# A change to a kernel

A Trainium2 kernel in raw Bass for eight cores. Each change is traced through the code before it is run; then its result is given, and at the end why.

## The inputs

From the reference program:

~~~python
D_MODEL = 1024
BATCH = 8
SEQ = 4096
DEPTH = 1
RET_HEADS = 4
RET_DK = 128
RET_DV = 256
RET_CHUNK = 128
DIFF_HEADS = 4
DIFF_DK = 128
DIFF_DV = 256
Q_BLOCK = 128
ROPE_THETA = 10000.0
N_GROUPS = 4
EXPERTS_PER_GROUP = 8
N_EXPERTS = 32
TOP_K = 2
D_EXPERT = 512
MOE_BLOCK = 128
EPS = 1e-6
RET_V = 1024
DIFF_V = 1024
IN_OFFSETS = (512, 1024, 2048, 3072, 4096, 5120, 6144, 7168)
D_IN = 8192
def setup_inputs(seed: int = 0) -> dict:
    key = jax.random.key(seed)
    ks = jax.random.split(key, 24)
    f32 = jnp.float32
    D = D_MODEL
    def nrm(k, shape, scale):
        return jax.random.normal(k, shape, f32) * scale
    return {
        "x": nrm(ks[0], (BATCH, SEQ, D), 1.0),
        "c": nrm(ks[1], (BATCH, D), 1.0),
        "positions": jnp.broadcast_to(jnp.arange(SEQ, dtype=jnp.int32)[None, :], (BATCH, SEQ)),
        "w_ada": nrm(ks[2], (DEPTH, D, 6 * D), D ** -0.5),
        "b_ada": nrm(ks[3], (DEPTH, 6 * D), 0.02),
        "norm_mix": 1.0 + nrm(ks[4], (DEPTH, D), 0.02),
        "w_in": nrm(ks[5], (DEPTH, D, D_IN), D ** -0.5),
        "w_ret_o": nrm(ks[6], (DEPTH, RET_V, D), RET_V ** -0.5),
        "w_diff_o": nrm(ks[7], (DEPTH, DIFF_V, D), DIFF_V ** -0.5),
        "lam_q1": nrm(ks[8], (DEPTH, DIFF_DK), 0.1),
        "lam_k1": nrm(ks[9], (DEPTH, DIFF_DK), 0.1),
        "lam_q2": nrm(ks[10], (DEPTH, DIFF_DK), 0.1),
        "lam_k2": nrm(ks[11], (DEPTH, DIFF_DK), 0.1),
        "diff_norm": 1.0 + nrm(ks[12], (DEPTH, DIFF_DV), 0.02),
        "w_out": nrm(ks[13], (DEPTH, D, D), D ** -0.5),
        "norm_ffn": 1.0 + nrm(ks[14], (DEPTH, D), 0.02),
        "w_router_group": nrm(ks[15], (DEPTH, D, N_GROUPS), D ** -0.5),
        "b_router_group": nrm(ks[16], (DEPTH, N_GROUPS), 0.01),
        "w_router_expert": nrm(ks[17], (DEPTH, D, N_GROUPS * EXPERTS_PER_GROUP), D ** -0.5),
        "b_router_expert": nrm(ks[18], (DEPTH, N_GROUPS * EXPERTS_PER_GROUP), 0.01),
        "w_exp_gate": nrm(ks[19], (DEPTH, N_EXPERTS, D, D_EXPERT), D ** -0.5),
        "w_exp_up": nrm(ks[20], (DEPTH, N_EXPERTS, D, D_EXPERT), D ** -0.5),
        "w_exp_down": nrm(ks[21], (DEPTH, N_EXPERTS, D_EXPERT, D), D_EXPERT ** -0.5),
        "norm_final": 1.0 + nrm(ks[22], (D,), 0.02),
    }
~~~

## The kernel

This version passes the check below. Parts that the changes do not touch are left out, as marked.

~~~python
import math
from contextlib import ExitStack
import numpy as np
import ml_dtypes
import concourse.bass as bass
import concourse.mybir as mybir
from concourse.bass_utils import run_bass_kernel_spmd
F32 = mybir.dt.float32
BF16 = mybir.dt.bfloat16
I32 = mybir.dt.int32
AF = mybir.ActivationFunctionType
ALU = mybir.AluOpType
AX = mybir.AxisListType
S_LEN = 4096
D = 1024
NT = 32
NG = 8
# ... lines 18 to 20 left out
N_EXP = 32
D_EXP = 512
RB = 128
NL = 5
LB = -(-((2 * S_LEN + N_EXP * (RB - 1)) // RB) // NL)
NBLK = NL * LB
# ... lines 27 to 70 left out
def declare(nc):
# ... lines 72 to 102 left out
    d.hT = dscr("hT_d", [128, 8, S_LEN], BF16)
    d.roT = dscr("roT_d", [128, 8, S_LEN], BF16)
    d.doT = dscr("doT_d", [128, 8, S_LEN], BF16)
# ... lines 106 to 114 left out
class Alloc:
# ... lines 116 to 119 left out
    def sb(self, shape, dt, name):
        Alloc.count += 1
        return self.stack.enter_context(self.nc.sbuf_tensor(name + "_%d" % Alloc.count, list(shape), dt))
# ... lines 123 to 125 left out
    def sem(self, name):
        return self.stack.enter_context(self.nc.semaphore(name))
class Sems:
# ... lines 129 to 131 left out
    def sem(self, name):
        self.held.append(self.nc.alloc_semaphore(name=name))
        return self.held[-1]
    def sems(self, name, n):
        return [self.sem(name + "%d" % i) for i in range(n)]
# ... lines 137 to 143 left out
def convert(e, d, d_wb, i):
    dst, src = [(d.wb_eg, d.w_eg), (d.wb_eu, d.w_eu), (d.wb_ed, d.w_ed)][i // N_EXP]
    r = i % N_EXP
    e.dma_start(out=dst[r * 128:(r + 1) * 128, :], in_=src[r * 128:(r + 1) * 128, :]).then_inc(d_wb, 16)
def rstd_dve(e, ss, n, sem):
    return e.tensor_scalar(out=ss[:], in0=ss[:], scalar1=1.0 / n, scalar2=EPS, op0=ALU.mult, op1=ALU.add).then_inc(sem, 1)
def load_wd(e, d, w, h, sem):
    w = w[:].rearrange("p (k n) -> p k n", k=8)
    for i, c0 in enumerate((3072, 4096, 5120)):
        e.dma_start(out=w[:, :, i * 256:(i + 1) * 256], in_=d.w_in_v[:, :, c0 + h * 256:c0 + (h + 1) * 256]).then_inc(sem, 16)
def load_wc(e, d, t):
    for (r, src) in [(t.r4, d.w_ret_o), (t.r3, d.w_diff_o)]:
        e.dma_start(out=r[:].rearrange("p (k n) -> p k n", k=8), in_=src.rearrange("(kc p) n -> p kc n", p=128)).then_inc(t.d_wc, 16)
    for (r, k0, k1) in [(t.r0, 0, 3), (t.r1, 3, 6), (t.r2, 6, 8)]:
        e.dma_start(out=r[:].rearrange("p (k n) -> p k n", n=2048), in_=d.w_in_v[:, k0:k1, 6144:8192]).then_inc(t.d_wc, 16)
def rope_sems(q, p):
    s = Names()
    s.sw, s.t1, s.t2, s.rp = (q.sem(p + x) for x in ("swap", "t1", "t2", "rope"))
    return s
def stage_ret(nc, d, t):
    cdecay = CONSTS["_cdecay"]
    U = 4 * NG
    with ExitStack() as ph:
# ... lines 167 to 169 left out
        s_sq, s_ms, s_rt, s_xnv, s_xnp = (q.sem("s_n" + x) for x in ("sq", "ms", "rt", "xnv", "xnp"))
        s_nt, s_nea, s_nev = q.sem("s_ntr"), q.sem("s_nea"), q.sem("s_nev")
        s_pj, s_ev, rs = q.sem("s_rproj"), q.sem("s_revac"), rope_sems(q, "s_r")
        s_S, s_PT, s_KT, s_ktc, s_KV, s_U, s_sb = (q.sem("s_" + x) for x in ("S", "PT", "KT", "ktc", "KV", "U", "sb"))
        s_O, s_osq, s_oms, s_ort, s_on, s_tr, s_ro, s_mh = (q.sem("s_" + x) for x in ("O", "osq", "oms", "ort", "on", "rtr", "ro", "mhalf"))
        d_c, d_k, d_pos, d_ada = q.sem("d_c"), q.sem("d_k"), q.sems("d_pos", 2), q.sems("d_ada", 3)
        s_cv, s_ca, s_sl, s_md, s_mv, s_tb, s_ts = (q.sem("s_" + x) for x in ("cvtV", "cvtA", "silu", "mod", "modT", "table", "sin"))
# ... lines 177 to 191 left out
        hg = [a.sb([128, 8, 512], BF16, "hg%d" % i) for i in range(2)]
# ... lines 193 to 226 left out
        def wait_bank(e, u, k):
            x = 8 * u + k - 3
            if x >= 0:
                w, j = divmod(x, 8)
                if j in (2, 4):
                    e.wait_ge(rs.t2, 2 * w + j // 2)
# ... lines 233 to 235 left out
        with nc.Block() as block:
            @block.sync
            def sp(e):
                def load_x(i):
                    if i >= 3:
                        wait_xn(e, i - 3)
                    e.dma_start(out=xt[i % 3][:], in_=d.x[i * 128:(i + 1) * 128, :]).then_inc(d_x[i % 3], 16)
# ... lines 243 to 249 left out
                for i in range(5):
                    load_x(i)
                    load_ada(i + 3)
                for i in range(5, 8):
                    load_x(i)
                for u in range(U + 4):
                    if u % 4 == 1 and u // 4 + 2 < NG:
# ... lines 257 to 259 left out
                    if u % 4 == 0 and u < U:
                        g = u // 4
                        wait_rounds(e, 4 * g + 4)
                        e.dma_start(out=d.hT[:, :, g * 512:(g + 1) * 512], in_=hg[g % 2][:]).then_inc(d_hst[g % 2], 16)
                    if u + 8 < NT:
                        load_x(u + 8)
                    if u >= 4:
# ... lines 267 to 269 left out
                        e.dma_start(out=d.roT[:, 2 * h:2 * h + 2, g * 512:(g + 1) * 512], in_=ro[v % 2][:]).then_inc(d_ro[v % 2], 16)
                for i in range(2):
                    e.wait_ge(d_ro[i], 16 * U // 2)
                    e.wait_ge(d_hst[i], 16 * NG // 2)
            @block.gpsimd
            def pool(e):
# ... lines 276 to 318 left out
                for u in range(U + 2):
# ... lines 320 to 329 left out
                    if u < N_CVR:
                        convert(e, d, t.d_wb, u)
                    if u == N_CVR:
                        load_wd(e, d, t.r0, 0, t.d_wd0)
            @block.tensor
            def pe(e):
                def proj(u, k):
                    g, h = divmod(u, 4)
                    x = hg[g % 2]
# ... lines 339 to 351 left out
                def swap(u, i):
                    p = wait_bank(e, u, (2, 4)[i])
                    e.wait_ge(s_ev, 6 * u + i + 1)
                    e.matmul(p[:], lhsT=t.swapm[:], rhs=qsb[i][:], start=True, stop=True).then_inc(rs.sw, 1)
                def scores(v):
                    e.wait_ge(rs.rp, 2 * v + 2)
# ... lines 358 to 454 left out
            def act(e):
# ... lines 456 to 462 left out
                def round_(r):
# ... lines 464 to 467 left out
                    for k in range(2):
                        c = 2 * p + k
                        ins = e.activation(out=hg[g % 2][:, c, :], in_=pKN[:, k, :], func=AF.Identity,
                                           bias=t.modT[:, c:c + 1], scale=t.A1[:, c:c + 1])
                    ins.then_inc(s_nea, 1)
                def half(u, i):
                    p = pA[(8 * u + i) % 3]
                    e.wait_ge(s_pj, 6 * u + i + 1)
                    if u >= 1:
                        e.wait_ge(rs.sw, 2 * u + i - 1)
                        e.wait_ge(rs.t1, 2 * u + i - 1)
# ... lines 479 to 506 left out
                def table(g, k):
                    e.wait_ge(s_tb, 10 * g + 5 * k + 5)
                    dst = (t.sinT, t.cosT)[k][:, g * 512:(g + 1) * 512]
                    if k == 0:
                        e.activation(out=dst, in_=red[0], func=AF.Sin, scale=t.vec[:, 1:2]).then_inc(s_ts, 1)
                    else:
                        e.activation(out=dst, in_=red[1], func=AF.Sin).then_inc(s_ts, 1)
# ... lines 514 to 520 left out
                for (dst, src) in [(t.ident, d.k_ident_bf), (t.swapm, d.k_swap), (t.tri, d.k_tri), (t.aj, d.k_aj),
                                   (t.epsx, d.k_epsx), (bT, d.bT)]:
                    e.dma_start(out=dst[:], in_=src).then_inc(d_k, 16)
# ... lines 524 to 537 left out
                for u in range(U + 2):
# ... lines 539 to 559 left out
                    if u % 4 < 2 and u // 4 + 1 < NG:
                        table(u // 4 + 1, u % 4)
            @block.vector
            def dve(e):
# ... lines 564 to 566 left out
                def round_(r):
# ... lines 568 to 571 left out
                    for k in range(2):
                        c = 2 * p + k
                        ins = e.tensor_scalar(out=hg[g % 2][:, c, :], in0=pKN[:, k, :], scalar1=t.A1[:, c:c + 1],
                                              scalar2=t.modT[:, c:c + 1], op0=ALU.mult, op1=ALU.add)
                    ins.then_inc(s_nev, 1)
                def rope(u, i):
# ... lines 578 to 583 left out
                    if u >= 1:
                        e.wait_ge(rs.rp, r - 1)
                    e.tensor_tensor(out=t1[i][:], in0=qsb[i][:], in1=t.cosT[:, sl], op=ALU.mult).then_inc(rs.t1, 1)
                    e.wait_ge(rs.sw, r + 1)
                    e.tensor_tensor(out=t2[i][:], in0=p[:], in1=t.sinT[:, sl], op=ALU.mult).then_inc(rs.t2, 1)
                    e.wait_ge(rs.t2, r + 1)
                    e.wait_ge(rs.t1, r + 1)
# ... lines 591 to 594 left out
                    dst = rqT[u % 3] if i == 0 else rkT[u % 2]
                    e.tensor_tensor(out=dst[:], in0=t1[i][:], in1=t2[i][:], op=ALU.add).then_inc(rs.rp, 1)
# ... lines 597 to 678 left out
                for u in range(U + 3):
# ... lines 680 to 697 left out
                    if u % 4 < 2 and u // 4 + 1 < NG:
                        table(u // 4 + 1, u % 4)
        q.close()
def stage_diff(nc, d, t):
    with ExitStack() as ph:
        a = Alloc(nc, ph)
        q = Sems(nc)
        d_w, d_h, d_do = q.sems("d_wd", 2), q.sems("d_hd", 2), q.sems("d_do", 2)
        s_pj, s_ev, rs = q.sem("s_dproj"), q.sem("s_devac"), rope_sems(q, "s_d")
        s_sc, s_ex, s_tri, s_pv, s_o, s_oA, s_oV, s_one = (
            q.sem("s_" + x) for x in ("sc", "ex", "tri", "pv", "oend", "oA", "oV", "dvone"))
        s_c, s_e1, s_e2, s_e3, s_l, s_e4, s_e5 = (q.sem("s_epi" + x) for x in ("c", "a", "sq", "ms", "ln", "rt", "don"))
        s_dt, s_dc = q.sem("s_dtr"), q.sem("s_dcopy")
        W = [r[:].rearrange("p (k n) -> p k n", k=8) for r in (t.r0, t.r1)]
        hTg = [t.r3[:, i * 4096:(i + 1) * 4096].rearrange("p (k n) -> p k n", k=8) for i in range(2)]
# ... lines 713 to 716 left out
        doT = [a.sb([128, 2, 512], BF16, "doT%d" % i) for i in range(2)]
# ... lines 718 to 725 left out
        osb = [a.sb([128, 2, 2, 257], F32, "osb%d" % i) for i in range(2)]
        rl = [a.sb([128, 2, 2], F32, "rl%d" % i) for i in range(2)]
        a1 = [a.sb([128, 256], F32, "a1_%d" % i) for i in range(2)]
        a2 = [a.sb([128, 2, 256], F32, "a2_%d" % i) for i in range(2)]
        ass = [a.sb([128, 2], F32, "ass%d" % i) for i in range(2)]
        ajk = t.free
        d_ad, d_bb, d_cl = q.sems("d_adr", 2), q.sems("d_bbr", 2), q.sem("d_lamn")
        s_cb, s_m2, s_m2v, s_lam, s_lex = (q.sem("s_" + x) for x in ("scolb", "modr", "modrv", "lam", "lamexp"))
        scolb = a.sb([128, 8, 128], BF16, "scolb")
        wad = [t.r4[:, i * 4096:(i + 1) * 4096].rearrange("p (k n) -> p k n", k=8) for i in range(2)]
        bb = [a.sb([128, 512], F32, "bbr%d" % i) for i in range(2)]
        nff = t.nfb
        lamt = a2[0][:].rearrange("p a (b x) -> p (a b) x", b=2)
        lprod = a1[0][:].rearrange("p (a x) -> p a x", a=2)
        lsum = a.sb([128, 2], F32, "lsum")
        dest = [t.g1b, t.B2b, t.A2b, t.g2b]
        w_ada_v = d.w_ada.rearrange("(kc p) n -> p kc n", p=128)
        def mod_piece(h, g):
            return 4 * h + g // 2 if h < 2 and g % 2 == 1 else None
        NQ = S_LEN // 256
        first = [sum(i + 1 for i in range(qg)) for qg in range(NQ + 1)]
        NP = first[NQ]
        pairs = [(qg, m) for qg in range(NQ) for m in range(qg + 1)]
        sc_scale = 128.0 ** -0.5
        def epi_at(qg, m):
            done = min(m, 4)
            return range(done, 5) if m == qg else ([m] if m < 5 else [])
# ... lines 753 to 758 stand in the diff
                e.dma_start(out=nff[:], in_=d.aux[0:1, 7 * D:8 * D].partition_broadcast(128)).then_inc(d_cl, 16)
                for G in range(4 * NG):
                    g = G % NG
                    c = mod_piece(G // NG, g)
                    if c is not None:
                        if c >= 2:
                            e.wait_ge(s_m2v, c - 1)
                        o = 2 * D + c * 512
# ... lines 767 to 773 stand in the diff
                def store(h, g):
                    G = h * NG + g
                    e.wait_ge(s_dc, 4 * (G + 1))
                    e.dma_start(out=d.doT[:, 2 * h:2 * h + 2, g * 512:(g + 1) * 512], in_=doT[G % 2][:]).then_inc(d_do[G % 2], 16)
                def load_ada(c):
                    if c < 8:
                        if c >= 2:
# ... lines 781 to 786 stand in the diff
                    if h + 1 < 4:
                        if h >= 1:
                            e.wait_ge(s_pj, 48 * h)
                        load_wd(e, d, (t.r0, t.r1)[(h + 1) % 2], h + 1, d_w[(h + 1) % 2])
                    for g in range(NG):
                        if h >= 1:
                            store(h - 1, g)
                        c = mod_piece(h, g)
                        if c is not None:
                            load_ada(c + 2)
                    if h < 4:
                        if h == 3:
                            e.wait_ge(s_m2, 8)
                            e.wait_ge(s_pj, 192)
                            e.wait_ge(rs.rp, 128)
                            load_wc(e, d, t)
                        for k in range(N_CVH[h]):
                            e.wait_ge(s_sc, NP * h + (10 if h < 3 else 5) * k + 1)
                            convert(e, d, t.d_wb, N_CVR + sum(N_CVH[:h]) + k)
                for i in range(2):
                    e.wait_ge(d_do[i], 16 * 4 * NG // 2)
            @block.tensor
            def pe(e):
                def proj(h, g, i):
                    G = h * NG + g
                    s = G * 6 + i
                    p, w, x = pS[s % 4 // 2][:, s % 2, :], W[h % 2], hTg[G % 2]
                    if i == 0:
                        e.wait_ge(d_h[G % 2], 16 * (G // 2 + 1))
                    if s == 0:
                        e.wait_ge(t.d_wd0, 48)
# ... lines 818 to 832 left out
                def swap(h, g, i):
                    r = (h * NG + g) * 4 + i
                    e.wait_ge(s_ev, (h * NG + g) * 6 + i + 1)
# ... lines 836 to 839 left out
                    else:
                        e.wait_ge(rs.t2, r - 1)
                    e.matmul(psw[r % 2][:], lhsT=t.swapm[:], rhs=qsb[r % 2][:], start=True, stop=True).then_inc(rs.sw, 1)
                def turn(h, b):
                    E = h * NT + b
# ... lines 845 to 855 left out
                def score(h, n):
# ... lines 857 to 862 left out
                    if m == 0:
                        e.wait_ge(rs.rp, 32 * h + 4 * (qg // 2 + 1))
# ... lines 865 to 878 left out
                def pv(h, n):
# ... lines 880 to 885 left out
                    if n == 0:
                        e.wait_ge(rs.t2, 32 * (h + 1))
# ... lines 888 to 919 left out
                for h in range(5):
                    for g in range(NG):
# ... lines 922 to 942 left out
            def act(e):
# ... lines 944 to 978 left out
                for h in range(4):
                    for g in range(NG):
                        G = h * NG + g
                        for i in range(6):
                            s = G * 6 + i
                            p = pS[s % 4 // 2][:, s % 2, :]
                            e.wait_ge(s_pj, s + 1)
                            if i < 4:
                                r = G * 4 + i
                                if r >= 2:
                                    e.wait_ge(rs.sw, r - 1)
                                    e.wait_ge(rs.t1, r - 1)
# ... lines 991 to 1013 left out
            def dve(e):
                def rope(h, g, i):
                    G = h * NG + g
                    r = G * 4 + i
                    sl = slice(g * 512, (g + 1) * 512)
                    x1, x2 = t1[r % 2], t2[r % 2]
                    e.wait_ge(s_ev, G * 6 + i + 1)
                    if r >= 2:
                        e.wait_ge(rs.rp, r - 1)
                    e.tensor_tensor(out=x1[:], in0=qsb[r % 2][:], in1=t.cosT[:, sl], op=ALU.mult).then_inc(rs.t1, 1)
                    e.wait_ge(rs.sw, r + 1)
                    e.tensor_tensor(out=x2[:], in0=psw[r % 2][:], in1=t.sinT[:, sl], op=ALU.mult).then_inc(rs.t2, 1)
                    e.wait_ge(rs.t2, r + 1)
                    if g == 0 and h > 0:
                        e.wait_ge(s_sc, NP * h)
                    dst = (dqT if i < 2 else dkT)[:, i % 2, sl]
                    e.tensor_tensor(out=dst, in0=x1[:], in1=x2[:], op=ALU.add).then_inc(rs.rp, 1)
                def copy_out(h, b):
                    E = h * NT + b
                    G, k = divmod(E, 4)
                    e.wait_ge(s_dt, E + 1)
                    if k == 0 and G >= 2:
                        e.wait_ge(d_do[G % 2], 16 * (G // 2))
                    e.tensor_copy(doT[G % 2][:, :, k * 128:(k + 1) * 128], pdt[b % 2][:, :, 0:128]).then_inc(s_dc, 1)
# ... lines 1038 to 1097 left out
                for h in range(5):
                    for g in range(NG):
# ... lines 1100 to 1106 left out
                        if c is not None:
                            mod(c)
                    if h == 4:
                        break
                    for n in range(NP):
                        qg, m = pairs[n]
                        Q = h * NQ + qg
                        P = h * NP + n
                        if m == qg:
                            mask(Q, P, 0)
                            mask(Q, P, 1)
                            if Q >= 2:
                                e.wait_ge(s_e1, 2 * (Q - 1))
                            for (qb, c) in [(0, 0), (0, 1), (1, 0)]:
                                e.wait_ge(s_o, 2 * Q + 1 + qb)
                                e.tensor_copy(osb[Q % 2][:, qb, c, :], pO[qb][c][:, 0:257]).then_inc(s_oV, 1)
                        if qg > 0:
                            for k in epi_at(qg, m):
                                epi(Q - 1, k)
                    for k in range(5):
                        epi(h * NQ + NQ - 1, k)
        q.close()
def stage_gate(nc, d, t):
    with ExitStack() as ph:
        a = Alloc(nc, ph)
        q = Sems(nc)
        d_wo, d_k, d_in, d_m = q.sem("d_wo"), q.sem("d_ko"), q.sems("d_gin", 2), q.sems("d_mst", 2)
# ... lines 1134 to 1142 stand in the diff
        m1 = [a.sb([128, 512], F32, "m1%d" % i) for i in range(2)]
        m2 = [a.sb([128, 512], F32, "m2%d" % i) for i in range(2)]
# ... lines 1145 to 1150 stand in the diff
                    e.wait_ge(s_mm, it + 1)
                    if n == 0 and g >= 2:
                        e.wait_ge(d_m[g % 2], 16 * (g // 2))
                    e.tensor_tensor(out=mg[g % 2][:, n, :], in0=m1[it % 2][:], in1=m2[it % 2][:], op=ALU.add).then_inc(s_mg, 1)
                    if it % 2 == 0 and it // 2 < N_CVG:
                        convert(e, d, t.d_wb, N_CVT - N_CVG + it // 2)
                    if n == 7:
                        e.wait_ge(s_mg, it + 1)
                        e.dma_start(out=d.mT[:, :, g * 512:(g + 1) * 512], in_=mg[g % 2][:]).then_inc(d_m[g % 2], 16)
                for i in range(2):
                    e.wait_ge(d_m[i], 16 * NG // 2)
            @block.sync
            def sp(e):
                for g in range(NG):
                    sl = slice(g * 512, (g + 1) * 512)
                    if g == 2:
                        for (dst, src) in [(t.identf, d.k_ident_f), (t.wrt, d.w_rt.rearrange("(kc p) n -> p kc n", p=128)),
                                           (t.ltri, d.k_ltri), (t.onesf, d.k_ones), (t.iota_b, d.k_iota)]:
                            e.dma_start(out=dst[:], in_=src).then_inc(d_k, 16)
# ... lines 1170 to 1177 stand in the diff
                e.wait_ge(t.d_wc, 80)
# ... lines 1179 to 1186 stand in the diff
                    for (p, w, x) in [(P4[0], Wro, rg), (P4[1], Wdo, dg)]:
                        mm8(e, p[:], lambda k: w[:, k, ns], lambda k: x[g % 2][:, k, :])
                    for (p, c0) in [(P4[2], 0), (P4[3], 1024)]:
                        ns = slice(c0 + n * 128, c0 + (n + 1) * 128)
                        ins = mm8(e, p[:], lambda k: Wg[k][:, ns], lambda k: hg[g % 2][:, k, :])
                    ins.then_inc(s_b, 1)
            @block.scalar
            def act(e):
                for it in range(8 * NG):
                    P4 = pp[(it % 2) * 4:(it % 2) * 4 + 4]
                    e.wait_ge(s_b, it + 1)
                    if it >= 2:
                        e.wait_ge(s_mm, it - 1)
                    e.activation(out=sg[(it % 2) * 2][:], in_=P4[2][:], func=AF.Sigmoid)
                    e.activation(out=sg[(it % 2) * 2 + 1][:], in_=P4[3][:], func=AF.Sigmoid).then_inc(s_sg, 1)
            @block.vector
            def dve(e):
                for it in range(8 * NG):
                    P4 = pp[(it % 2) * 4:(it % 2) * 4 + 4]
                    e.wait_ge(s_sg, it + 1)
                    if it >= 2:
                        e.wait_ge(s_mg, it - 1)
                    e.tensor_tensor(out=m1[it % 2][:], in0=P4[0][:], in1=sg[(it % 2) * 2][:], op=ALU.mult)
                    e.tensor_tensor(out=m2[it % 2][:], in0=P4[1][:], in1=sg[(it % 2) * 2 + 1][:], op=ALU.mult).then_inc(s_mm, 1)
                    if it >= 2 * 8 and it % 2 == 0 and it // 2 < 16:
                        k = it // 2 - 8
                        e.wait_ge(d_wo, 16)
                        e.tensor_tensor(out=t.Wo[:, k, :], in0=t.Wo[:, k, :], in1=t.g1b[:], op=ALU.mult)
        q.close()
def stage_out(nc, d, t):
    with ExitStack() as ph:
# ... lines 1218 to 1220 left out
        s_a2, s_a2v, s_wr, s_b2, s_bb = (q.sem("s_" + x) for x in ("A2tr", "A2v", "wr", "B2w", "rbb"))
        d_x, d_x1, d_h2 = q.sems("d_xo", NB), q.sems("d_x1s", NB), q.sems("d_h2s", 2)
        s_o, s_x1, s_sq, s_ms, s_rt, s_mh = (q.sem("s_op" + x) for x in ("mm", "x1", "sq", "ms", "rt", "mh"))
        s_tr, s_ea, s_ev, s_ha, s_hb, s_lg, s_pr = (q.sem("s_h2" + x) for x in ("tr", "ea", "ev", "a", "b", "lg", "pr"))
# ... lines 1225 to 1238 left out
        with nc.Block() as block:
# ... lines 1240 to 1258 left out
            def sp(e):
                def load_m(g):
                    if g < NG:
# ... lines 1262 to 1264 left out
                def load_x(i):
                    if i < NT:
                        if i >= NB:
                            e.wait_ge(s_x1, 2 * (i - NB + 1))
                        e.dma_start(out=xt[i % NB][:], in_=d.x[i * 128:(i + 1) * 128, :]).then_inc(d_x[i % NB], 16)
# ... lines 1270 to 1273 left out
                load_x(0)
                load_x(1)
                load_m(1)
                load_m(2)
                for i in range(NT):
                    load_x(i + 2)
# ... lines 1280 to 1291 left out
            def pe(e):
# ... lines 1293 to 1316 left out
                for r in range(4):
                    src = (t.A2b, t.B2b)[r // 2]
                    if r >= 2:
                        e.wait_ge(s_a2v, r - 1)
                    for c in range(4):
                        cc = r % 2 * 4 + c
                        ins = e.transpose(pT2[r % 2][:, c, :], src[:, cc * 128:(cc + 1) * 128], t.identf[:])
# ... lines 1324 to 1359 left out
            def dve(e):
# ... lines 1361 to 1376 left out
                for r in range(4):
                    dst = t.A2[:, r * 4:r * 4 + 4] if r < 2 else t.modT[:, 16 + r * 4:20 + r * 4]
                    e.wait_ge(s_a2, r + 1)
                    e.tensor_copy(dst, pT2[r % 2][:, :, 0]).then_inc(s_a2v, 1)
# ... lines 1381 to 1409 left out
def routing(nc, d, t, q, a, lgall):
    s_v, s_x, s_p, s_oh, s_op, s_pt = (q.sem("s_rt" + x) for x in ("v", "x", "p", "oh", "op", "pt"))
# ... lines 1412 to 1437 left out
    first = a.sb([128, NL], F32, "first")
# ... lines 1439 to 1454 left out
    with nc.Block() as block:
# ... lines 1456 to 1481 left out
        def dve(e):
# ... lines 1483 to 1527 left out
            src, dst = pcs, csa
            sh = 1
            while sh < NT:
                e.wait_ge(s_v, n)
                e.tensor_copy(dst[:, 0:sh, :], src[:, 0:sh, :]).then_inc(s_v, 1)
                e.tensor_tensor(out=dst[:, sh:NT, :], in0=src[:, sh:NT, :], in1=src[:, 0:NT - sh, :], op=ALU.add).then_inc(s_v, 1)
                n += 2
                src, dst = dst, (csb if dst is csa else csa)
                sh *= 2
            incl = src
# ... lines 1538 to 1540 left out
            e.tensor_tensor(out=dst[:], in0=incl[:], in1=pcs[:], op=ALU.subtract).then_inc(s_v, 1)
# ... lines 1542 to 1544 left out
            for hh in range(2):
                e.tensor_tensor(out=rank[:, hh * 16:(hh + 1) * 16, :].rearrange("p t e -> p (t e)"), in0=ppr[hh][:],
                                in1=dst[:, hh * 16:(hh + 1) * 16, :].rearrange("p t e -> p (t e)"), op=ALU.add).then_inc(s_v, 1)
# ... lines 1548 to 1597 left out
            e.tensor_scalar(out=blkf[:], in0=blkf[:], scalar1=-MAGIC, scalar2=None, op0=ALU.add).then_inc(s_v, 1)
            e.wait_ge(s_v, n + 5)
            e.scalar_tensor_tensor(out=rowf[:], in0=blkf[:], scalar=-128.0, in1=destf[:], op0=ALU.mult, op1=ALU.add).then_inc(s_v, 1)
            e.wait_ge(s_v, n + 6)
            for c in range(4):
                cs = slice(c * 8, (c + 1) * 8)
                if c >= 2:
                    e.wait_ge(s_op, c - 1)
                e.tensor_tensor(out=ohr[c % 2][:], in0=t.iota_b[:].unsqueeze(1).unsqueeze(1).to_broadcast([128, 8, 2, 128]),
                                in1=rowf[:, cs, :].unsqueeze(3).to_broadcast([128, 8, 2, 128]), op=ALU.is_equal).then_inc(s_oh, 1)
                if c >= 2:
                    e.wait_ge(s_x, 3 + c - 2)
                e.tensor_tensor(out=ohb[c % 2][:], in0=t.iota_b[:, 0:NBLK].unsqueeze(1).unsqueeze(1).to_broadcast([128, 8, 2, NBLK]),
                                in1=blkf[:, cs, :].unsqueeze(3).to_broadcast([128, 8, 2, NBLK]), op=ALU.is_equal).then_inc(s_oh, 1)
                e.wait_ge(s_oh, 3 * c + 2)
                e.tensor_tensor(out=oh2[c % 2][:, :, :, 0, :], in0=ohb[c % 2][:],
                                in1=t.iota_b[:, cs].unsqueeze(2).unsqueeze(3).to_broadcast([128, 8, 2, NBLK]), op=ALU.mult).then_inc(s_oh, 1)
            e.wait_ge(s_op, 4)
            e.scalar_tensor_tensor(out=slotf[:], in0=ptok[:, 0, :], scalar=128.0, in1=dummy[:], op0=ALU.mult, op1=ALU.add).then_inc(s_pt, 1)
            e.wait_ge(s_pt, 1)
            e.tensor_tensor(out=slotf[:], in0=slotf[:], in1=ptok[:, 1, :], op=ALU.add).then_inc(s_pt, 1)
            e.wait_ge(s_pt, 2)
            e.tensor_copy(t.sloti[:], slotf[:]).then_inc(s_pt, 1)
def stage_moe(nc, d, t):
    with ExitStack() as ph:
        a = Alloc(nc, ph)
        q = Sems(nc)
# ... lines 1625 to 1632 stand in the diff
        pXT = a.ps([128, 8, 128], BF16, "pXT")
        pG = [a.ps([128, 512], F32, "pG%d" % i) for i in range(2)]
        pU = [a.ps([128, 512], F32, "pU%d" % i) for i in range(2)]
        pAT = a.ps([128, 4, 128], BF16, "pAT")
        pY = [a.ps([128, 512], F32, "pY%d" % i) for i in range(2)]
        sgt = [a.sb([128, 512], BF16, "sgt%d" % i) for i in range(2)]
        actt = [a.sb([128, 512], BF16, "act%d" % i) for i in range(2)]
        actT = [a.sb([128, 4, 128], BF16, "actT%d" % i) for i in range(2)]
        yb = [a.sb([128, D], F32, "yblk%d" % i) for i in range(NY)]
        xb = [a.sb([128, D], BF16, "xb_%d" % i) for i in range(NX)]
        xT = [a.sb([128, 8, 128], BF16, "xT3_%d" % i) for i in range(3)]
        def row(s):
            return s % NL * LB + s // NL
        with nc.Block() as block:
            @block.gpsimd
            def pool(e):
                last_tok, last_row = e.to_reg(S_LEN - 1), e.to_reg(N_EXP * 128 - 1)
                def load_x(b):
                    if b >= NBLK:
# ... lines 1652 to 1657 stand in the diff
                def load_w(b, w, rows, sem):
                    if b < NBLK:
                        e.indirect_dma_start(out=w[b % NL][:, :], out_offset=None, in_=rows[:, :],
# ... lines 1661 to 1668 stand in the diff
                for b in range(NBLK):
                    load_x(b + NL)
                    e.wait_ge(s_g, b + 1)
                    load_w(b + NL, W1, d.wb_eg, d_w1)
                    if b >= 1:
                        e.wait_ge(s_u, b)
                        load_w(b - 1 + NL, W3, d.wb_eu, d_w3)
                    if b >= 2:
                        e.wait_ge(s_y, 2 * (b - 2) + 2)
                        load_w(b - 2 + NL, W2, d.wb_ed, d_w2)
            @block.tensor
            def pe(e):
                def stage_a(b):
                    e.wait_ge(d_xb[b % NX], 16 * (b // NX + 1))
                    if b >= 1:
                        e.wait_ge(s_xT, b)
                    for c in range(8):
                        ins = e.transpose(pXT[:, c, :], xb[b % NX][:, c:D:8], t.ident[:])
                    ins.then_inc(s_tx, 1)
                def stage_b(b):
                    e.wait_ge(s_xT, b + 1)
                    if b >= 2:
                        e.wait_ge(s_ac, b - 1)
                    for (p, w, dw, sem) in [(pG, W1, d_w1, s_g), (pU, W3, d_w3, s_u)]:
                        e.wait_ge(dw[b % NL], 16 * (b // NL + 1))
                        mm8(e, p[b % 2][:], lambda k: xT[b % 3][:, k, :],
                            lambda k: w[b % NL][:, k * D_EXP:(k + 1) * D_EXP]).then_inc(sem, 1)
                def turn(b):
                    e.wait_ge(s_ac, b + 1)
                    if b >= 1:
                        e.wait_ge(s_aT, b)
                    for c in range(4):
                        ins = e.transpose(pAT[:, c, :], actt[b % 2][:, c:D_EXP:4], t.ident[:])
                    ins.then_inc(s_ta, 1)
                def down(b):
                    e.wait_ge(s_aT, b + 1)
                    e.wait_ge(d_w2[b % NL], 16 * (b // NL + 1))
                    for half in range(2):
                        if b >= 1:
                            e.wait_ge((s_yv, s_ya)[half], b)
                        mm8(e, pY[half][:], lambda k: actT[b % 2][:, k, :],
                            lambda k: W2[b % NL][:, k * D + half * 512:k * D + (half + 1) * 512], n=4).then_inc(s_y, 1)
# ... lines 1711 to 1721 left out
            def act(e):
                def silu(b):
                    e.wait_ge(s_g, b + 1)
                    if b >= 2:
                        e.wait_ge(s_ac, b - 1)
                    e.activation(out=sgt[b % 2][:], in_=pG[b % 2][:], func=AF.Silu).then_inc(s_sg, 1)
                silu(0)
                for b in range(NBLK):
                    e.wait_ge(s_ta, b + 1)
                    if b >= 2:
                        e.wait_ge(s_y, 2 * (b - 1))
                    e.activation(out=actT[b % 2][:], in_=pAT[:], func=AF.Copy).then_inc(s_aT, 1)
                    if b + 1 < NBLK:
                        silu(b + 1)
                    e.wait_ge(s_y, 2 * b + 2)
                    if b >= NY:
                        e.wait_ge(d_y[b % NY], 16 * (b // NY))
                    e.activation(out=yb[b % NY][:, 512:1024], in_=pY[1][:], func=AF.Copy).then_inc(s_ya, 1)
            @block.sync
            def sp(e):
                for b in range(NBLK):
                    e.wait_ge(s_yv, b + 1)
                    e.wait_ge(s_ya, b + 1)
                    e.dma_start(out=d.ypad[row(b) * 128:(row(b) + 1) * 128, :], in_=yb[b % NY][:]).then_inc(d_y[b % NY], 16)
                for i in range(NY):
                    e.wait_ge(d_y[i], 16 * ((NBLK - 1 - i) // NY + 1))
            @block.vector
            def dve(e):
                def copy_x(b):
                    e.wait_ge(s_tx, b + 1)
                    if b >= 3:
                        e.wait_ge(s_u, b - 2)
                    e.tensor_copy(xT[b % 3][:], pXT[:]).then_inc(s_xT, 1)
                def gate(b):
                    e.wait_ge(s_sg, b + 1)
                    e.wait_ge(s_u, b + 1)
# ... lines 1758 to 1763 stand in the diff
                for b in range(NBLK):
                    if b + 2 < NBLK:
                        copy_x(b + 2)
                    if b + 1 < NBLK:
                        gate(b + 1)
                    e.wait_ge(s_y, 2 * b + 1)
                    if b >= NY:
                        e.wait_ge(d_y[b % NY], 16 * (b // NY))
                    e.tensor_copy(yb[b % NY][:, 0:512], pY[0][:]).then_inc(s_yv, 1)
        q.close()
def stage_fin(nc, d, t):
    with ExitStack() as ph:
        a = Alloc(nc, ph)
        q = Sems(nc)
        NB = 4
        d_nf = q.sem("d_nf")
        d_g, d_x, d_o = q.sems("d_fg", NB), q.sems("d_fx", NB), q.sems("d_fo", NB)
        s_a, s_w, s_g, s_r, s_sq, s_ms, s_rt, s_rc, s_o = (
            q.sem("s_f" + x) for x in ("y0", "y1", "gate", "res", "sq", "ms", "rt", "rc", "out"))
        y0 = [a.sb([128, D], F32, "y0t%d" % i) for i in range(NB)]
        y1 = [a.sb([128, D], F32, "y1t%d" % i) for i in range(NB)]
        x1t = [a.sb([128, D], F32, "x1t%d" % i) for i in range(NB)]
        ot = [a.sb([128, D], F32, "ot%d" % i) for i in range(NB)]
        junk = a.sb([128, D], BF16, "junk")
        ssq = [a.sb([128, 1], F32, "ss%d" % i) for i in range(NB)]
        with nc.Block() as block:
            @block.gpsimd
            def pool(e):
# ... lines 1792 to 1797 left out
                def gate(i):
                    e.wait_ge(s_w, i + 1)
                    e.tensor_tensor(out=ot[i % NB][:], in0=ot[i % NB][:], in1=t.g2b[:], op=ALU.mult).then_inc(s_g, 1)
# ... lines 1801 to 1816 left out
            def dve(e):
# ... lines 1818 to 1828 left out
                for i in range(NT):
# ... lines 1830 to 1832 left out
                    e.wait_ge(s_g, i + 1)
# ... lines 1834 to 1857 left out
def build():
    nc = bass.Bass("TRN2", target_bir_lowering=False)
    d = declare(nc)
    with ExitStack() as es:
        a = Alloc(nc, es)
        t = Names()
        t.ident = a.sb([128, 128], BF16, "ident")
        t.cst = a.sb([128, 512], F32, "cst")
        t.identf, t.ltri, t.onesf, t.iota_b = (t.cst[:, i * 128:(i + 1) * 128] for i in range(4))
        t.vec = a.sb([128, 4], F32, "vec")
        t.modT = a.sb([128, 64], F32, "modT")
        t.A1 = a.sb([128, 8], F32, "A1")
        t.A2 = a.sb([128, 8], F32, "A2")
        t.g1b = a.sb([128, D], F32, "g1b")
        t.g2b = a.sb([128, D], F32, "g2b")
        nfx = a.sb([128, NT * 36], F32, "nfx")
        t.nfb = nfx[:, 0:D]
        t.lgall = nfx[:].rearrange("p (i n) -> p i n", i=NT)
        t.free = nfx[:, D:NT * 36].bitcast(BF16)
        t.dnb = a.sb([128, 256], F32, "dnb")
        t.rbb = a.sb([128, 36], F32, "rbb")
        t.neglam = a.sb([128, 1], F32, "neglam")
        t.wAB = a.sb([128, NT, 2], F32, "wAB")
        t.A2b = a.sb([128, D], F32, "A2b")
        t.B2b = a.sb([128, D], F32, "B2b")
        t.desti = a.sb([128, NT, 2], I32, "desti")
        t.widx = a.sb([128, NBLK], I32, "widx")
# ... lines 1885 to 1891 stand in the diff
            t.aj = r.sb([128, 4], F32, "aj")
            t.epsx = r.sb([128, 4], F32, "epsx")
# ... lines 1894 to 1899 stand in the diff
            t.r2 = r.sb([128, 4096], BF16, "r2")
            t.r3 = r.sb([128, 8192], BF16, "r3")
            t.r4 = r.sb([128, 8192], BF16, "r4")
            stage_diff(nc, d, t)
            t.Wo = r.sb([128, 8, D], BF16, "Wo")
            stage_gate(nc, d, t)
            stage_out(nc, d, t)
        stage_route(nc, d, t)
        stage_moe(nc, d, t)
        stage_fin(nc, d, t)
    return nc
def make_in_maps(inputs):
    f = lambda k: np.ascontiguousarray(np.asarray(inputs[k]))
    x = f("x")
    c = f("c")
    pos = f("positions").astype(np.int32)
    aux = np.concatenate([f("b_ada")[0], f("norm_mix")[0], f("norm_ffn")[0], f("norm_final"), f("diff_norm")[0],
                          f("b_router_group")[0], f("b_router_expert")[0]]).astype(np.float32)[None, :]
    lam = np.stack([f("lam_q1")[0], f("lam_k1")[0], f("lam_q2")[0], f("lam_k2")[0]]).astype(np.float32)
    w_rt = np.ascontiguousarray(np.concatenate([f("w_router_group")[0], f("w_router_expert")[0]], axis=1))
    bT = np.ascontiguousarray(np.concatenate([f("b_ada")[0][:2 * D], f("norm_mix")[0]]).reshape(24, 128).T)
    shared = {
        "bT": bT,
        "w_ada": f("w_ada")[0], "aux": aux, "w_in": f("w_in")[0], "w_ret_o": f("w_ret_o")[0], "w_diff_o": f("w_diff_o")[0],
        "w_out": f("w_out")[0], "lam": lam, "w_rt": w_rt, "w_exp_gate": f("w_exp_gate")[0].reshape(N_EXP * 128, 8 * D_EXP), "w_exp_up": f("w_exp_up")[0].reshape(N_EXP * 128, 8 * D_EXP),
        "w_exp_down": f("w_exp_down")[0].reshape(N_EXP * 128, 4 * D),
    }
# ... lines 1927 to 1946 left out
~~~

## The check

Each version is built for the chip and then run in the instruction-level simulator with its race detector on. The run must end, and the outputs must be finite and agree with the reference within bounds. A version can fail by a data race, a semaphore race, a deadlock, NaN or inf, wrong values, a read of memory that it has not written, or a refusal by the build. The simulator fills memory that was never written with NaN and refuses most reads of bytes that still belong to an earlier tile. The race detector takes semaphore waits and drains, with what follows from them, as order. Queue order serves between TensorE's matmuls and transposes, except in the row-tile case below; on another engine it does not order a compute instruction's write after an earlier compute instruction's read, whatever the distance. It also counts as data races, when nothing orders them, two engines on one PSUM bank and 32-partition quadrant, reads included; two matmuls from different row tiles of one tiling mode into one bank and quadrant; and two Pool instructions in which different Q7 cores both read or both write the same 16 partitions, the cores being counted from each operand's start partition. A wait on an engine's compute instruction covers its earlier compute instructions. Most reads of SBUF or PSUM bytes last written under another tensor's name are refused, padding included.

## Change 1, to the kernel above

~~~diff
--- before.py
+++ after.py
@@ -753,6 +753,11 @@
         with nc.Block() as block:
             @block.sync
             def sp(e):
+                def load_h(G):
+                    e.dma_start(out=hTg[G % 2][:], in_=d.hT[:, :, G % NG * 512:(G % NG + 1) * 512]).then_inc(d_h[G % 2], 16)
+                load_h(0)
+                load_h(1)
+                e.wait_ge(d_h[0], 16)
                 for r in range(4):
                     e.dma_start(out=lamt[:, r, :], in_=d.lam[r:r + 1, :].partition_broadcast(128)).then_inc(d_cl, 16)
                 e.dma_start(out=t.dnb[:], in_=d.aux[0:1, 9 * D:9 * D + 256].partition_broadcast(128)).then_inc(d_cl, 16)
@@ -767,7 +772,10 @@
                         e.dma_start(out=bb[c % 2][:], in_=d.aux[0:1, o:o + 512].partition_broadcast(128)).then_inc(d_bb[c % 2], 16)
                     if G >= 2:
                         e.wait_ge(s_pj, 6 * (G - 1))
-                    e.dma_start(out=hTg[G % 2][:], in_=d.hT[:, :, g * 512:(g + 1) * 512]).then_inc(d_h[G % 2], 16)
+                        load_h(G)
+                e.wait_ge(rs.rp, 128)
+                for (dst, src) in [(t.rg0, d.roT), (t.hg0, d.hT)]:
+                    e.dma_start(out=dst, in_=src[:, :, 0:512]).then_inc(t.d_g0, 16)
             @block.gpsimd
             def pool(e):
                 e.memset(dv[:, :, 256:258], 1.0).then_inc(s_one, 1)
@@ -781,6 +789,7 @@
                             e.wait_ge(s_m2, c - 1)
                         o = 2 * D + c * 512
                         e.dma_start(out=wad[c % 2][:], in_=w_ada_v[:, :, o:o + 512]).then_inc(d_ad[c % 2], 16)
+                e.wait_ge(d_h[0], 16)
                 load_ada(0)
                 load_ada(1)
                 for h in range(5):
@@ -1134,9 +1143,9 @@
         s_b, s_sg, s_mm, s_mg = q.sem("s_branch"), q.sem("s_sig"), q.sem("s_mul"), q.sem("s_merge")
         Wro, Wdo = (r[:].rearrange("p (k n) -> p k n", k=8) for r in (t.r4, t.r3))
         Wg = [r[:, i * 2048:(i + 1) * 2048] for (r, n) in ((t.r0, 3), (t.r1, 3), (t.r2, 2)) for i in range(n)]
-        rg = [a.sb([128, 8, 512], BF16, "rg%d" % i) for i in range(2)]
+        rg = [t.rg0, a.sb([128, 8, 512], BF16, "rg1")]
         dg = [a.sb([128, 8, 512], BF16, "dg%d" % i) for i in range(2)]
-        hg = [a.sb([128, 8, 512], BF16, "hg%d" % i) for i in range(2)]
+        hg = [t.hg0, a.sb([128, 8, 512], BF16, "hg1")]
         mg = [a.sb([128, 8, 512], BF16, "mg%d" % i) for i in range(2)]
         pp = [a.ps([128, 512], F32, "pp%d" % i) for i in range(8)]
         sg = [a.sb([128, 512], BF16, "sg%d" % i) for i in range(4)]
@@ -1145,6 +1154,7 @@
         with nc.Block() as block:
             @block.gpsimd
             def pool(e):
+                e.wait_ge(d_in[0], 16)
                 e.dma_start(out=t.Wo[:], in_=d.w_out.rearrange("(kc p) n -> p kc n", p=128)).then_inc(d_wo, 16)
                 for it in range(8 * NG):
                     g, n = divmod(it, 8)
@@ -1170,8 +1180,10 @@
                         e.dma_start(out=t.rbb[:], in_=d.aux[0:1, 9 * D + 256:9 * D + 292].partition_broadcast(128)).then_inc(d_k, 16)
                     if g >= 2:
                         e.wait_ge(s_b, 8 * (g - 1))
-                    for (dst, src) in [(rg, d.roT), (dg, d.doT), (hg, d.hT)]:
+                    for (dst, src) in [(dg, d.doT), (rg, d.roT), (hg, d.hT)][0:1 if g == 0 else 3]:
                         e.dma_start(out=dst[g % 2][:], in_=src[:, :, sl]).then_inc(d_in[g % 2], 16)
+                    if g == 0:
+                        e.wait_ge(d_in[0], 16)
                 e.wait_ge(d_k, 96)
             @block.tensor
             def pe(e):
@@ -1179,8 +1191,10 @@
                 for it in range(8 * NG):
                     g, n = divmod(it, 8)
                     P4 = pp[(it % 2) * 4:(it % 2) * 4 + 4]
+                    if it == 0:
+                        e.wait_ge(t.d_g0, 32)
                     if n == 0:
-                        e.wait_ge(d_in[g % 2], 48 * (g // 2 + 1))
+                        e.wait_ge(d_in[g % 2], 48 * (g // 2) + (16 if g % 2 == 0 else 48))
                     if it >= 2:
                         e.wait_ge(s_mm, it - 1)
                     ns = slice(n * 128, (n + 1) * 128)
@@ -1625,8 +1639,8 @@
         NX, NY = 8, 4
         d_w1, d_w3, d_w2 = q.sems("d_we1", NL), q.sems("d_we3", NL), q.sems("d_we2", NL)
         d_xb, d_y = q.sems("d_xb", NX), q.sems("d_yb", NY)
-        s_tx, s_xT, s_g, s_u, s_sg, s_ac, s_ta, s_aT, s_y, s_yv, s_ya = (
-            q.sem("s_m" + x) for x in ("tx", "xT", "g", "u", "sg", "ac", "ta", "aT", "y", "yv", "ya"))
+        s_tx, s_xT, s_g, s_u, s_sg, s_ac, s_ta, s_aT, s_y, s_yv, s_ya, s_clr = (
+            q.sem("s_m" + x) for x in ("tx", "xT", "g", "u", "sg", "ac", "ta", "aT", "y", "yv", "ya", "clr"))
         W1 = [a.sb([128, 8 * D_EXP], BF16, "W1_%d" % i) for i in range(NL)]
         W3 = [a.sb([128, 8 * D_EXP], BF16, "W3_%d" % i) for i in range(NL)]
         W2 = [a.sb([128, 4 * D], BF16, "W2_%d" % i) for i in range(NL)]
@@ -1652,6 +1666,8 @@
                         return
                     if b >= NX:
                         e.wait_ge(s_tx, b - NX + 1)
+                    else:
+                        e.wait_ge(s_clr, b + 1)
                     e.indirect_dma_start(out=xb[b % NX][:, :], out_offset=None, in_=d.h2[:, :],
                                          in_offset=bass.IndirectOffsetOnAxis(ap=t.sloti[:, row(b):row(b) + 1], axis=0),
                                          bounds_check=last_tok, oob_is_err=False).then_inc(d_xb[b % NX], 16)
@@ -1661,8 +1677,11 @@
                                              in_offset=bass.IndirectOffsetOnAxis(ap=t.widx[:, row(b):row(b) + 1], axis=0),
                                              bounds_check=last_row, oob_is_err=False).then_inc(sem[b % NL], 16)
                 e.wait_ge(t.d_wb, 16 * N_CVT)
+                load_x(0)
+                load_x(1)
                 for b in range(NL):
-                    load_x(b)
+                    if b + 2 < NL:
+                        load_x(b + 2)
                     load_w(b, W1, d.wb_eg, d_w1)
                     load_w(b, W3, d.wb_eu, d_w3)
                     load_w(b, W2, d.wb_ed, d_w2)
@@ -1758,6 +1777,8 @@
                     if b >= 2:
                         e.wait_ge(s_ta, b - 1)
                     e.tensor_tensor(out=actt[b % 2][:], in0=pU[b % 2][:], in1=sgt[b % 2][:], op=ALU.mult).then_inc(s_ac, 1)
+                for x in xb:
+                    e.memset(x[:], 0.0).then_inc(s_clr, 1)
                 copy_x(0)
                 copy_x(1)
                 gate(0)
@@ -1885,7 +1906,7 @@
         t.wrt = a.sb([128, 8, 36], F32, "wrt")
         t.scol = a.sb([128, 8], BF16, "scol")
         t.sloti = a.sb([128, NBLK], I32, "sloti")
-        t.d_wb, t.d_wd0, t.d_wc = a.sem("d_wb"), a.sem("d_wfirst"), a.sem("d_wc")
+        t.d_wb, t.d_wd0, t.d_wc, t.d_g0 = a.sem("d_wb"), a.sem("d_wfirst"), a.sem("d_wc"), a.sem("d_gfirst")
         with ExitStack() as rope:
             r = Alloc(nc, rope)
             t.swapm = r.sb([128, 128], BF16, "swap")
@@ -1894,6 +1915,7 @@
             t.tri = r.sb([128, 128], BF16, "tri")
             t.cosT = r.sb([128, S_LEN], BF16, "cosT")
             t.sinT = r.sb([128, S_LEN], BF16, "sinT")
+            t.rg0, t.hg0 = (x[:].rearrange("p (k n) -> p k n", k=8) for x in (t.cosT, t.sinT))
             t.r0 = r.sb([128, 6144], BF16, "r0")
             stage_ret(nc, d, t)
             t.r1 = r.sb([128, 6144], BF16, "r1")
~~~

### Trace

1. Hunks in order.
 - stage_diff, sync queue: new `load_h(G)`; `load_h(0)`, `load_h(1)` and `wait_ge(d_h[0], 16)` come before the `lam` loads. Touches `hTg` (in `t.r3`) and `d_h`.
 - Same queue: `load_h(G)` only for G >= 2. After the loop, a wait on `rs.rp` 128 and two DMAs into `t.rg0` and `t.hg0`, on `t.d_g0`.
 - stage_diff, Pool: `wait_ge(d_h[0], 16)` before `load_ada(0)`.
 - stage_gate: `rg[0]` and `hg[0]` become the views `t.rg0` and `t.hg0`.
 - stage_gate, Pool: `wait_ge(d_in[0], 16)` before the `Wo` load.
 - stage_gate, sync: g = 0 loads only `dg`, then waits on `d_in[0]`.
 - stage_gate, PE: waits on `t.d_g0` 32 and new `d_in` counts.
 - stage_moe: semaphore `s_clr`, eight DVE memsets of `xb`, a wait in `load_x`, reordered first loads.
 - build: `t.d_g0` and the views of `cosT` and `sinT`.

2. First `hTg` loads. `d.hT[:, :, G % NG * 512:(G % NG + 1) * 512]` parses as (G % NG) * 512: G = 0 gives 0:512, G = 31 gives 3584:4096, the old slices. G = 0 and 1 come once, before the loop, and the `if G >= 2` arm issues 2 to 31, so 16 loads land on each `d_h`. G = 2 waits `s_pj` >= 6, the six projections of G = 0; G = 31 waits 180, which covers G = 29, the last user of slot 1. The source `d.hT` is complete: stage_ret's sync queue ends with `e.wait_ge(d_hst[i], 16 * NG // 2)`. The wait on `d_h[0]` has its DMA just ahead on the same queue with nothing before it, so it cannot hang.

3. `d_cl` still gets the same six DMAs (four `lam`, `dnb`, `nff`). They are only later, and the sync queue needs nothing from their consumers before issuing them.

4. Pool's wait on `d_h[0]` >= 16. Could another increment meet it? The only early one is `load_h(0)`; the next on this semaphore is `load_h(2)`. That one is issued after the sync queue has itself waited for 16, and after `s_pj` 6, which needs PE's own wait on `d_h[0]`. So the increments 17 to 32 follow all of the first 16.

   Pool may still sit before its wait when 17 arrives, because nothing printed makes `load_h(2)` depend on Pool. The threshold 16 is nevertheless always reached by the same DMA, so what the wait proves does not vary. This is the same shape as the sync queue's wait for `s_pj` 6 while PE goes on to 7. Only a detector that demanded order between every later increment and every earlier wait would object; that is a residue of risk rather than a finding.

5. The Pool wait cannot close a cycle: `load_h(0)` depends on no engine, and the `s_one` memset precedes the wait.

6. Prefetch into `cosT` and `sinT`. `t.rg0` and `t.hg0` are `[128, 4096]` BF16 viewed as 8 x 512, and the DMA source is `[128, 8, 512]`; shapes and dtypes agree. Are the tables still being read when the DMA writes? In `rope` the `cosT` product increments `rs.t1`, the `sinT` product `rs.t2`, and the add that increments `rs.rp` follows `wait_ge(rs.t2, r + 1)`. The last r is (3*8+7)*4+3 = 127, so `rs.rp` 128 is the last add on the vector queue, and a wait on an engine's compute instruction covers its earlier compute instructions. All table reads are therefore done.

   128 is also the final total and Pool's own `load_wc` waits for it, so it is reachable. `d.roT` was finished in stage_ret by `e.wait_ge(d_ro[i], 16 * U // 2)`. Other readers of the tables in the elided parts of stage_diff cannot be seen; the printed readers are the two products.

7. The prefetch outlives stage_diff. `t.d_g0` comes from `a.sem` in build, so `q.close()` does not hold it, and `cosT` and `sinT` sit in the `rope` stack until stage_out is over. PE waits for 32, the sum of both DMAs, before its first matmul, so no partial count is used. The name is unchanged too: the bytes are written and read through `cosT` and `sinT`, never under a fresh tensor.

8. `d_in` counts. `[0:1 if g == 0 else 3]` slices 0:1 at g = 0, which is `dg`, now first in the list. `d_in[0]` totals: g = 0 gives 16, g = 2 64, g = 4 112, g = 6 160. PE waits 48*(g//2)+16: 16, 64, 112, 160. `d_in[1]`: 48, 96, 144, 192, and PE waits the same numbers. Each later load waits `s_b` >= 8*(g-1): at g = 2, `s_b` 8 says PE finished its reads of `rg[0]`, `dg[0]` and `hg[0]`. PE had by then waited on `t.d_g0`, so the g = 2 overwrite of `cosT` also follows the prefetch's write.

9. Pool's wait on `d_in[0]` >= 16 against g = 2's increments. The g = 2 loads need `s_b` 8, so PE it = 7, which waits `s_mm` 6; DVE it = 5 waits `s_mg` 4; that is Pool it = 3, after Pool's wait. So here even full order holds. The dg load at g = 0 has no wait before it, so neither this wait nor the sync one hangs. `Wo` is loaded later, but DVE still waits `d_wo` 16 before scaling it, at it = 16.

10. stage_gate's allocations shrink by two 8 KiB buffers per partition. `rg[g % 2][:, k, :]` and `dst[g % 2][:]` index an AP, as `hTg` does.

11. stage_moe. `for x in xb: e.memset(x[:], 0.0)` gives `s_clr` 1 to 8 in buffer order. `load_x(b)` for b < 8 waits b + 1, which is exactly the memset of `xb[b]`; the DMA write follows the memset. For b = 8 the wait is `s_tx` 1, PE's transposes from `xb[0]`, which themselves waited `d_xb[0]`, after the memset. The memsets stand ahead of `copy_x(0)` and wait on nothing, so Pool cannot block. A memset of BF16 in SBUF on the vector engine is legal.

12. First loads: 0, 1, then b = 0, 1, 2 give 2, 3, 4, and the main loop starts at `load_x(5)`. Each index occurs once, so every `d_xb` slot counts as before. The weight loads are unchanged. Rows that an out-of-range index leaves unwritten now hold zero.

13. Semaphores: one more for the whole kernel and one in stage_moe, whose own list is 15 + 12 + 12 = 39. The Trainium skill gives 256 per core, so this growth is small.

14. Weighing. The riskiest new access is the write of `cosT` and `sinT` while rope may still read them; `e.wait_ge(rs.rp, 128)` closes it on one side and `e.wait_ge(t.d_g0, 32)` on the other. The one remaining doubt is how strictly the detector treats Pool's `d_h[0]` wait beside later increments; those increments cannot supply the first 16. A pass is expected.

Verdict before the run: it passes the check (chance of passing: 85 in 100).

### Result

The version passed the check.

## Why change 1 passed

A near version produced NaN or inf:

~~~text
NonfiniteError: pXT_251 has 247 nan elements, 0.188446044921875%
~~~

From that version to this one:

~~~diff
--- before.py
+++ after.py
@@ -1640,6 +1640,6 @@
         d_w1, d_w3, d_w2 = q.sems("d_we1", NL), q.sems("d_we3", NL), q.sems("d_we2", NL)
         d_xb, d_y = q.sems("d_xb", NX), q.sems("d_yb", NY)
-        s_tx, s_xT, s_g, s_u, s_sg, s_ac, s_ta, s_aT, s_y, s_yv, s_ya = (
-            q.sem("s_m" + x) for x in ("tx", "xT", "g", "u", "sg", "ac", "ta", "aT", "y", "yv", "ya"))
+        s_tx, s_xT, s_g, s_u, s_sg, s_ac, s_ta, s_aT, s_y, s_yv, s_ya, s_clr = (
+            q.sem("s_m" + x) for x in ("tx", "xT", "g", "u", "sg", "ac", "ta", "aT", "y", "yv", "ya", "clr"))
         W1 = [a.sb([128, 8 * D_EXP], BF16, "W1_%d" % i) for i in range(NL)]
         W3 = [a.sb([128, 8 * D_EXP], BF16, "W3_%d" % i) for i in range(NL)]
@@ -1667,4 +1667,6 @@
                     if b >= NX:
                         e.wait_ge(s_tx, b - NX + 1)
+                    else:
+                        e.wait_ge(s_clr, b + 1)
                     e.indirect_dma_start(out=xb[b % NX][:, :], out_offset=None, in_=d.h2[:, :],
                                          in_offset=bass.IndirectOffsetOnAxis(ap=t.sloti[:, row(b):row(b) + 1], axis=0),
@@ -1776,4 +1778,6 @@
                         e.wait_ge(s_ta, b - 1)
                     e.tensor_tensor(out=actt[b % 2][:], in0=pU[b % 2][:], in1=sgt[b % 2][:], op=ALU.mult).then_inc(s_ac, 1)
+                for x in xb:
+                    e.memset(x[:], 0.0).then_inc(s_clr, 1)
                 copy_x(0)
                 copy_x(1)
~~~

The riskiest place is `xb`. The gather uses `bounds_check=last_tok, oob_is_err=False`; `dummy` likely puts the indices of a wholly unused block out of range (the lines filling `dummy` are left out), so its rows are skipped. `stage_a` still transposes all 128 rows. `e.memset(x[:], 0.0)`, ordered before each first gather by `e.wait_ge(s_clr, b + 1)`, defines those bytes.

The near version lacks just these lines, and its message names `pXT`, the transpose's output. Of 128 × 8 × 128 = 131072 elements, 247 are NaN. A never-written row would give 1024, so the NaN fill of whole rows does not fit. Old F32 bytes read as BF16 do: one low half in 256 is NaN-like, about 256 in a full tile. Likely a block that is all padding met leftovers, perhaps b = 4, whose `row` is 76 of 95 (not run).

The kernel before the change had no memset and passed; likely its leftovers decoded as finite. The change drops two buffers of 8 KiB per partition from `stage_gate`, which can move what lies there (not run). The deciding rule comes from the code and the message: a skipped gather row keeps its old bytes. The check refuses most reads of another tensor's bytes, yet the message reports NaN; why no refusal came first is not shown.

For `cosT` and `sinT`, `e.wait_ge(rs.rp, 128)` and `e.wait_ge(t.d_g0, 32)` hold.

On a chip. No chip run of this version is shown, and a pass in the simulator leaves that open.

The trace in hindsight. The forecast was right. Steps 11 and 12 hold the protecting lines, but treat the memset as harmless, not necessary; step 14 ranks `cosT` and `sinT` as riskiest.

Step 12 is false in "Rows that an out-of-range index leaves unwritten now hold zero": each buffer is cleared once, so this holds for a slot's first gather. From b = 8 a skipped row holds whatever that slot held before, an earlier block's row or zero.

The other counts stand: 180, 128, 16/64/112/160, 48/96/144/192 and 39.

The pass settles step 4's doubt about the detector and Pool's `d_h[0]` wait, and step 6's left-out readers in the simulator. Step 12's out-of-range indices rest on left-out lines.

To carry over. When a change moves or drops buffers ahead of a bounds-checked gather that skips rows, check what every skipped row of each buffer holds at first use, and that a clear is ordered before the gather.
